# A change to a kernel

A Trainium2 kernel in raw Bass. Each change is traced through the code before it is run; then its result is given, and at the end why.

## The inputs

From the reference program:

~~~python
D_MODEL = 2048
BATCH = 1
SEQ = 256
DEPTH = 1
ATTN_HEAD_DIM = 128
ATTN_HEADS = D_MODEL // ATTN_HEAD_DIM
ATTN_WIDTH = ATTN_HEADS * ATTN_HEAD_DIM
MOBA_BLOCK = 256
MOBA_TOPK = 3
QUERY_CHUNK = 32
SSM_EXPAND = 2
SSM_INNER = SSM_EXPAND * D_MODEL
SSM_HEAD_DIM = 64
SSM_HEADS = SSM_INNER // SSM_HEAD_DIM
SSM_GROUPS = 8
SSM_STATE = 128
SSM_CONV = 4
SSM_CHUNK = 128
SSM_CONV_DIM = SSM_INNER + 2 * SSM_GROUPS * SSM_STATE
N_BRANCHES = 2
D_FF = 4 * D_MODEL
IN_SPLITS = (ATTN_WIDTH, ATTN_WIDTH, ATTN_WIDTH, SSM_INNER, SSM_CONV_DIM, SSM_HEADS, N_BRANCHES * D_MODEL)
IN_COLS = 3 * ATTN_WIDTH + SSM_INNER + SSM_CONV_DIM + SSM_HEADS + N_BRANCHES * D_MODEL
EPS = 1e-6
NEG_INF = -1e30
kernel_name = "hybrid_moba_ssd_gated_block"
_drawn_inputs = setup_inputs
def setup_inputs(seed: int = 0) -> dict:
    key = jax.random.key(seed)
    ks = jax.random.split(key, 18)
    f32 = jnp.float32
    def normal(k, shape, scale):
        return jax.random.normal(k, shape, f32) * scale
    x = normal(ks[0], (BATCH, SEQ, D_MODEL), 1.0)
    mix_norm_w = 1.0 + normal(ks[1], (DEPTH, D_MODEL), 0.02)
    w_in = normal(ks[2], (DEPTH, D_MODEL, IN_COLS), D_MODEL ** -0.5)
    q_norm_w = 1.0 + normal(ks[3], (DEPTH, ATTN_HEAD_DIM), 0.02)
    k_norm_w = 1.0 + normal(ks[4], (DEPTH, ATTN_HEAD_DIM), 0.02)
    conv_w = normal(ks[5], (DEPTH, SSM_CONV, SSM_CONV_DIM), SSM_CONV ** -0.5)
    conv_b = normal(ks[6], (DEPTH, SSM_CONV_DIM), 0.01)
    dt0 = jnp.exp(jax.random.uniform(ks[7], (DEPTH, SSM_HEADS), f32, math.log(1e-3), math.log(1e-1)))
    dt_bias = dt0 + jnp.log(-jnp.expm1(-dt0))
    a_log = jnp.log(jax.random.uniform(ks[8], (DEPTH, SSM_HEADS), f32, 1.0, 16.0))
    d_skip = 1.0 + normal(ks[9], (DEPTH, SSM_HEADS), 0.02)
    ssm_norm_w = 1.0 + normal(ks[10], (DEPTH, SSM_INNER), 0.02)
    w_attn_out = normal(ks[11], (DEPTH, ATTN_WIDTH, D_MODEL), ATTN_WIDTH ** -0.5)
    w_ssm_out = normal(ks[12], (DEPTH, SSM_INNER, D_MODEL), SSM_INNER ** -0.5)
    w_out = normal(ks[13], (DEPTH, D_MODEL, D_MODEL), D_MODEL ** -0.5)
    mlp_norm_w = 1.0 + normal(ks[14], (DEPTH, D_MODEL), 0.02)
    w_up = normal(ks[15], (DEPTH, D_MODEL, D_FF), D_MODEL ** -0.5)
    w_down = normal(ks[16], (DEPTH, D_FF, D_MODEL), D_FF ** -0.5)
    return {"x": x, "mix_norm_w": mix_norm_w, "w_in": w_in, "q_norm_w": q_norm_w, "k_norm_w": k_norm_w,
            "conv_w": conv_w, "conv_b": conv_b, "dt_bias": dt_bias, "a_log": a_log, "d_skip": d_skip,
            "ssm_norm_w": ssm_norm_w, "w_attn_out": w_attn_out, "w_ssm_out": w_ssm_out, "w_out": w_out,
            "mlp_norm_w": mlp_norm_w, "w_up": w_up, "w_down": w_down}
def setup_inputs(seed=0):
    import zlib
    import numpy as np
    out = dict(_drawn_inputs(seed))
    spreads = {}
    factors = {'mix_norm_w': 3.267,
     'q_norm_w': 8.0,
     'k_norm_w': 8.0,
     'conv_b': 7.886,
     'd_skip': 200.0,
     'ssm_norm_w': 16.128,
     'mlp_norm_w': 10.126}
    for name, (base, spread) in spreads.items():
        noise = np.random.default_rng([zlib.crc32(name.encode()), seed]).standard_normal(out[name].shape)
        drawn = base * np.exp(spread * noise) if base else spread * noise
        out[name] = __import__('jax').numpy.asarray(drawn.astype(out[name].dtype))
    for name, factor in factors.items():
        out[name] = (out[name] * factor).astype(out[name].dtype)
    return out
~~~

## The kernel

This version passes the check below. Parts that the changes do not touch are left out, as marked.

~~~python
import concourse.bass as bass
from concourse import mybir
from contextlib import ExitStack
D = 2048
T = 256
P = 128
NTOK = T // P
HD = 128
NH = D // HD
INNER = 2 * D
SHD = 64
SNH = INNER // SHD
# ... lines 13 to 22 left out
COLS = 512
KT = D // P
UK = 2
US = KT // UK
# ... lines 27 to 32 left out
B_GATE = 40
B_SSM = 44
B_OUT = 52
B_MLP = 56
def build(nc, x, mix_norm_w, w_in, q_norm_w, k_norm_w, conv_w, conv_b, dt_bias, a_log, d_skip, ssm_norm_w,
          w_attn_out, w_ssm_out, w_out, mlp_norm_w, w_up, w_down, out):
# ... lines 39 to 44 stand in the diff
    x, w_in, w_attn_out, w_ssm_out = x[0], w_in[0], w_attn_out[0], w_ssm_out[0]
    w_out, w_up, w_down, out = w_out[0], w_up[0], w_down[0], out[0]
    ctx = ExitStack()
    with ctx:
        BASE = 16512
        KB = 1024
        at = {"RAW": 0, "HI": 16 * KB, "LO": 32 * KB, "A": 48 * KB, "B": 80 * KB, "C": 112 * KB, "D": 144 * KB,
              "E": 164 * KB, "W": 180 * KB}
        def sb(name, region, off, shape, dt=f32):
            return nc.alloc_sbuf_tensor_at(name, shape, dt, offset=BASE + at[region] + off)
# ... lines 55 to 64 left out
        hT_hi = sb("hT_hi", "B", 0, [P, KT, T], f32r)
        hT_lo = sb("hT_lo", "B", 16 * KB, [P, KT, T], f32r)
# ... lines 67 to 78 left out
        fT_hi = sb("fT_hi", "C", 0, [P, KT, T], f32r)
        fT_lo = sb("fT_lo", "C", 16 * KB, [P, KT, T], f32r)
# ... lines 81 to 92 left out
        arow = sb("arow", "W", 8 * KB, [P, HG, P])
        M = sb("M", "W", 0, [P, HG, P])
        zs = sb("zs", "W", 4 * KB, [P, NTOK, COLS])
        xf = sb("xf", "W", 12 * KB, [P, HG, SHD])
        xd = sb("xd", "W", 14 * KB, [P, HG, SHD])
        yoff = sb("yoff", "W", 16 * KB, [P, HG, SHD])
        BTg = sb("BTg", "W", 18 * KB, [P, T])
        CTg = sb("CTg", "W", 19 * KB, [P, T])
        cb01 = sb("cb01", "W", 20 * KB, [P, P])
        cbm = sb("cbm", "W", 20 * KB + 512, [P, P])
        dtT = sb("dtT", "W", 0, [P, T])
        la = sb("la", "W", 1 * KB, [P, NTOK, SNH])
        y_st = [sb(f"y_st{i}", "W", 4 * KB * i, [P, NTOK, GW]) for i in range(2)]
        blank = sb("blank", "W", 4 * KB, [P, P])
# ... lines 107 to 112 stand in the diff
            for s in shape[1:]:
                n *= s
            t = sb(name, "W", woff[0], shape, dt)
            woff[0] += -(-n // 32) * 32
            return t
        ident = small("ident", [P, P])
        tri = small("tri", [P, P])
        strict = small("strict", [P, P])
        tri_mid = sb("tri_mid", "W", 13 * KB, [P, P])
# ... lines 122 to 138 left out
        acumT = sb("acumT", "W", 12 * KB, [P, T])
# ... lines 140 to 150 left out
        assert BASE + at["W"] + woff[0] <= 229344, (woff[0], 229344 - BASE - at["W"])
# ... lines 152 to 156 left out
        ps = [ctx.enter_context(nc.psum_tensor(f"ps{i}", [P, 512], f32)) for i in range(8)]
        SETS = [(ps[0], ps[1]), (ps[2], ps[3]), (ps[4], ps[5])]
        def sem(name):
            return ctx.enter_context(nc.semaphore(name))
# ... lines 161 to 255 left out
        x_again = sem("x_again")
        h_sq = sem("h_sq")
        h_T = sem("h_T")
        hT_hi_done = sem("hT_hi_done")
        hT_lo_done = sem("hT_lo_done")
        hsum_done = sem("hsum_done")
# ... lines 262 to 268 stand in the diff
        last_tile0 = sem("last_tile0")
        last_tile1 = sem("last_tile1")
        stored = sem("stored")
        def fp(ap):
            return ap.bitcast(f32)
        def over(ap, axis, n):
            a = ap.unsqueeze(axis)
            shape = list(a.shape)
            shape[axis] = n
            return a.to_broadcast(shape)
        def heads(ap, n):
            return ap.rearrange("p (h d) -> p h d", h=n)
        def later(n):
            return not (isinstance(n, int) and n == 0)
        block = ctx.enter_context(nc.Block())
        @block.sync
        def _(sp):
            def load_block(b, w, row0, col0):
                for s in range(SLOTS if isinstance(b, int) and b == 0 else 0, US):
# ... lines 288 to 309 left out
            with sp.Fori(1, 4) as g:
# ... lines 311 to 313 left out
            with sp.Fori(0, 4) as m:
                load_block(B_CONV + m, w_in, 0, XBC0 + INNER + m * COLS)
            with sp.Fori(0, 8) as m:
                load_block(B_CONV + 4 + m, w_in, 0, XBC0 + m * COLS)
            def load_rows(n, g, c):
                if later(n):
# ... lines 320 to 335 left out
            with sp.Fori(2, 5) as j1:
                ssd_loads(j1)
            with sp.Fori(0, 4) as j:
                load_block(B_GATE + j, w_in, 0, GATE0 + D + j * COLS)
            with sp.Fori(0, 4) as j:
                load_block(B_SSM + 2 * j, w_ssm_out, 0, j * COLS)
                load_block(B_SSM + 2 * j + 1, w_ssm_out, D, j * COLS)
            with sp.Fori(0, 4) as j:
                load_block(B_OUT + j, w_out, 0, j * COLS)
            with sp.Fori(0, 4) as q:
                with sp.Fori(0, 4) as u:
                    load_block(B_MLP + 8 * q + u, w_up, 0, q * D + u * COLS)
                with sp.Fori(0, 4) as d:
# ... lines 349 to 359 left out
        def _(pe):
            mm = nc.tensor.matmul
            def transpose(dst, src):
                return nc.tensor.transpose(dst, src, ident[:, :])
            def first_unit(hi, lo):
                for kk in range(UK):
# ... lines 366 to 371 left out
                    for t in range(NTOK):
                        last = mm(SETS[0][t][:, :], hi[:, kk, t * P:(t + 1) * P], wlo[0][:, kk, :], start=False,
                                  stop=False)
                last.then_inc(unit_used, 1)
            def stream(b, k, uses, hi, lo, kt0=0, ready=None, after=None, first=None, from_unit=0):
                if later(uses):
                    pe.wait_ge(set_free[k], uses)
                for s in range(from_unit, US):
                    if ready:
                        ready(s)
# ... lines 382 to 384 left out
                    for t in range(NTOK):
                        for kk in range(UK):
# ... lines 387 to 392 left out
                            last = mm(dst, xl, whi[sl][:, kk, :], start=False, stop=(s == US - 1 and kk == UK - 1))
                        if first and t == 0 and s == US - 1:
                            last.then_inc(first, 1)
                    last.then_inc(unit_used, 1)
                    for f in (after or {}).get(s, ()):
# ... lines 398 to 406 left out
            def x_transposes(i):
                def f():
# ... lines 409 to 411 left out
                    for kk in range(2):
                        for t in range(NTOK):
                            kt = 2 * i + kk
                            last = transpose(ps[x_bank(i, kk)][:, kk * T + t * P:kk * T + (t + 1) * P],
                                             x_in[:, t, kt * P:(kt + 1) * P])
                    last.then_inc(x_T, 1)
# ... lines 418 to 422 left out
                def f():
                    pe.wait_ge(normed, 2 * n + 2)
                    if later(n):
                        pe.wait_ge(probT_ready, n)
                    transpose(ps[7][:, P:2 * P], prob[:, 0:P])
                    transpose(ps[7][:, 2 * P:3 * P], prob[:, P:2 * P])
                    transpose(ps[7][:, 0:P], prob[:, 2 * P:3 * P]).then_inc(p_T, 1)
# ... lines 430 to 452 left out
                def f():
                    if later(n):
                        pe.wait_ge(aT_lo_done, n)
                    mm(ps[6][:, 0:T], qT[:, hh, P:T], kT[:, hh, :], start=True, stop=True)
                    mm(ps[6][:, T:T + P], qT[:, hh, 0:P], kT[:, hh, 0:P], start=True, stop=True).then_inc(scores, 1)
                return f
            def qk_transposes(g):
                def f():
                    for i, (st, (ba, bb)) in enumerate(((q_st, SETS[0]), (k_st, SETS[1]))):
                        pe.wait_ge(qk_normed, 2 * g + i + 1)
                        pe.wait_ge(set_free[i], g + 1)
                        for hh in range(4):
                            for t in range(NTOK):
                                o = (hh % 2) * T + t * P
                                last = transpose((ba, bb)[hh // 2][:, o:o + P], st[:, t, hh * HD:(hh + 1) * HD])
                        last.then_inc(qk_T, 1)
                return f
            def par_transposes():
# ... lines 471 to 474 left out
                for i in range(2):
                    last = nc.tensor.transpose(ps[4][:, 128 * (i + 1):128 * (i + 1) + 96], prow[0:96, 1 + i, :],
                                               ident[0:96, 0:96])
                last.then_inc(par_T, 1)
            def dt_matmuls():
# ... lines 480 to 484 left out
                for kt in range(1, KT):
                    last = mm(ps[6][:, 0:T], dtw_hl[:, kt, :], xT_hi[:, kt, :], start=False, stop=(kt == KT - 1))
                last.then_inc(dt_mm, 1)
            def dt_transposes():
                pe.wait_ge(dtT_ready, 1)
                for t in range(NTOK):
                    last = transpose(ps[7][:, t * P:(t + 1) * P], dtT[:, t * P:(t + 1) * P])
                last.then_inc(dt_back, 1)
            def decay_matmuls():
# ... lines 494 to 499 left out
                for c in range(NTOK):
                    last = mm(ps[6][0:SNH, T + c * P:T + (c + 1) * P], la[:, c, :], tri_mid[:, :], start=True,
                              stop=True)
                last.then_inc(dec_mm, 1)
# ... lines 504 to 508 left out
            stream(B_QKV, 0, 0, xT_hi, xT_lo, ready=lambda s: pe.wait_ge(xT_lo_done, 2 * s + 2), after=a, from_unit=1)
# ... lines 510 to 524 left out
            def conv_T(m, i, staged, backs):
                def f():
# ... lines 527 to 533 left out
                    for c in range(4):
                        for t in range(NTOK):
                            o = (c % 2) * T + t * P
                            last = transpose(ps[4 + c // 2][:, o:o + P], c_st[i][:, t, c * P:(c + 1) * P])
                    last.then_inc(c_T, 1)
                return f
            def conv_back(m, src):
                def f():
                    pe.wait_ge(c_silu, m + 1)
                    for t in range(NTOK):
                        for c in range(4):
                            last = transpose(ps[4 + t][:, c * P:(c + 1) * P], src[:, c, t * P:(t + 1) * P])
                    last.then_inc(c_back, 1)
# ... lines 547 to 555 left out
            stream(B_CONV, 0, 4, xT_hi, xT_lo, after=a[0])
            pe.wait_ge(qkT_ready, 8)
            stream(B_CONV + 1, 1, 4, xT_hi, xT_lo, after=conv_after(0, 0, 5, 0, more=a[1]))
            stream(B_CONV + 2, 0, 5, xT_hi, xT_lo, after=conv_after(1, 1, 5, 0, more=a[2]))
            stream(B_CONV + 3, 1, 5, xT_hi, xT_lo, after=conv_after(2, 0, 6, 0))
            stream(B_CONV + 4, 0, 6, xT_hi, xT_lo, after=conv_after(3, 1, 6, 0))
            with pe.Fori(0, 3) as i:
                stream(B_CONV + 5 + 2 * i, 1, 6 + i, xT_hi, xT_lo, after=conv_after(4 + 2 * i, 0, 7 + i, 2 * i, cT))
                stream(B_CONV + 6 + 2 * i, 0, 7 + i, xT_hi, xT_lo, after=conv_after(5 + 2 * i, 1, 7 + i, 1 + 2 * i, cT))
            stream(B_CONV + 11, 1, 9, xT_hi, xT_lo, after=conv_after(10, 0, 10, 6, cT))
            def ssd_off(n, g):
                def f():
                    pe.wait_ge(xf_ready, n)
                    pe.wait_ge(cb01_ready, g + 1)
                    if later(g):
                        pe.wait_ge(yo_done, g)
                    mm(ps[7][:, :], cb01[:, :], xd[:, :, :].rearrange("p h d -> p (h d)"), start=True,
                       stop=True).then_inc(off_mm, 1)
                return f
            def ssd_y(n, c, g):
                def f():
# ... lines 577 to 580 left out
                    for hh in range(HG):
                        last = mm(ps[6][:, hh * SHD:(hh + 1) * SHD], M[:, hh, :], xf[:, hh, :], start=True,
                                  stop=True)
                    last.then_inc(y_mm, 1)
                return f
            def ssd_after(n, c, g):
                def seg():
                    pe.wait_ge(g_copied, g + 1)
                    if later(n):
# ... lines 590 to 592 left out
                if later(n):
# ... lines 594 to 599 left out
            def ssd_blocks(j):
                b = B_SSD + 4 * j
                stream(b, 0, 10 + 2 * j, xT_hi, xT_lo, after=ssd_after(4 * j, 0, 2 * j))
                stream(b + 1, 1, 10 + 2 * j, xT_hi, xT_lo, after=ssd_after(4 * j + 1, 1, 2 * j))
                stream(b + 2, 0, 11 + 2 * j, xT_hi, xT_lo, after=ssd_after(4 * j + 2, 0, 2 * j + 1))
                stream(b + 3, 1, 11 + 2 * j, aT_hi, aT_lo, after=ssd_after(4 * j + 3, 1, 2 * j + 1))
            ssd_blocks(0)
            with pe.Fori(1, 4) as j:
                ssd_blocks(j)
            def y_transposes(G, i):
                def f():
                    pe.wait_ge(y_copied, G + 1)
                    for c in range(4):
                        for t in range(NTOK):
                            o = (c % 2) * T + t * P
                            last = transpose(ps[4 + 2 * i + c // 2][:, o:o + P], y_st[i][:, t, c * P:(c + 1) * P])
                    last.then_inc(y_T, 1)
                return f
            with pe.Fori(0, 2) as i:
                for k in range(2):
                    jb = 2 * i + k
                    G = 2 * jb
                    stream(B_GATE + jb, k, 18 + i, xT_hi, xT_lo,
                           after={2: [y_transposes(G, 0)], 6: [y_transposes(G + 1, 1)]})
            def m_transposes(j):
                def f():
                    pe.wait_ge(m_ready, j + 1)
                    if later(j):
                        pe.wait_ge(gT_lo_done, 2 * j)
                    for c in range(4):
                        for t in range(NTOK):
                            o = (c % 2) * T + t * P
                            last = transpose(ps[4 + c // 2][:, o:o + P], m_st[:, t, c * P:(c + 1) * P])
                    last.then_inc(m_T, 1)
                return f
            stream(B_SSM, 0, 20, sT_hi, sT_lo, ready=lambda s: pe.wait_ge(sT_lo_done, 2 * s + 2))
            stream(B_SSM + 1, 1, 20, sT_hi, sT_lo, kt0=KT, ready=lambda s: pe.wait_ge(sT_lo_done, KT + 2 * s + 2))
            def ssm_out(j):
                stream(B_SSM + 2 * j, 0, 20 + j, sT_hi, sT_lo, after={3: [m_transposes(j - 1)]})
                stream(B_SSM + 2 * j + 1, 1, 20 + j, sT_hi, sT_lo, kt0=KT)
            ssm_out(1)
            with pe.Fori(2, 4) as j:
                ssm_out(j)
            def h_transposes(j):
                def f():
                    pe.wait_ge(set_free[j % 2], 25 + j // 2)
                    ba = 6 if j % 2 == 0 else 4
# ... lines 647 to 650 left out
                    for c in range(4):
                        for t in range(NTOK):
                            o = (c % 2) * T + t * P
                            last = transpose(ps[ba + c // 2][:, o:o + P],
                                             h[:, t, j * COLS + c * P:j * COLS + (c + 1) * P])
                    last.then_inc(h_T, 1)
                return f
            def merged_ready(s):
                if s == 0:
                    pe.wait_ge(gT_lo_done, 6)
                if s == 6:
                    pe.wait_ge(gT_lo_done, 8)
# ... lines 663 to 681 stand in the diff
                if s == 6:
                    pe.wait_ge(hT_lo_done, KT)
            def mlp(q):
# ... lines 685 to 700 stand in the diff
            with pe.Fori(1, 4) as q:
                mlp(q)
        @block.scalar
        def _(act):
            A = nc.scalar.activation
            def split(b, s):
# ... lines 707 to 709 left out
                if not (isinstance(b, int) and b == 0 and s < SLOTS):
                    act.wait_ge(unit_used, US * b + s - SLOTS + 1)
                A(whi[s % SLOTS][:, :, :], raw[s % SLOTS][:, :, :], ACT.Copy).then_inc(hi_ready, 1)
            def steps(b, work=None, last=False, early=None):
                for s in range(US):
                    for f in (early or {}).get(s, ()):
                        f()
                    if not (last and s + LEAD >= US):
# ... lines 718 to 728 left out
            A(gss[:, :], ident[:, 0:2], ACT.Copy)
            act.wait_ge(mix_T, 1)
            A(par[:, 0:KT], ps[0][:, 0:KT], ACT.Copy).then_inc(mix_ready, 1)
            act.wait_ge(mix_ready, 1)
            def x_hi(i):
                def f(kks=(0, 1)):
                    act.wait_ge(x_T, i + 1)
                    for kk in kks:
                        kt = 2 * i + kk
                        A(xT_hi[:, kt, :], ps[x_bank(i, kk)][:, kk * T:(kk + 1) * T], ACT.Copy,
                          scale=par[:, MIX_C + kt:MIX_C + kt + 1]).then_inc(xT_hi_done, 1)
# ... lines 740 to 742 left out
            A(whi[0][:, 0, :], raw[0][:, 0, :], ACT.Copy).then_inc(half_hi, 1)
            x_hi(0)((1,))
            act.wait_ge(raw_in[0], 16)
            A(whi[0][:, 1, :], raw[0][:, 1, :], ACT.Copy).then_inc(hi_ready, 1)
# ... lines 747 to 752 left out
            def dtw_round():
                act.wait_ge(dtw_loaded, 16)
                A(dtw_hl[:, :, 0:SNH], dtw[:, :, :], ACT.Copy).then_inc(dtw_hi_done, 1)
            def par_copy():
                act.wait_ge(par_T, 1)
                A(par[:, MLP_C:CW_C], ps[4][:, 0:CW_C - MLP_C], ACT.Copy)
                A(par[:, CW_C:CW_C + 96], ps[4][:, 128:224], ACT.Copy)
                A(par[:, CW_C + 96:NPAR], ps[4][:, 256:352], ACT.Copy).then_inc(par_ready, 1)
            def evac_qk(g, i, st):
                def f():
                    block_done(B_QKV + 3 * g + i)
                    if isinstance(g, int) and g == 0:
# ... lines 765 to 767 left out
                    A(st[:, 0, :], SETS[i][0][:, :], ACT.Copy, scale=rstd1[:, 0:1])
                    A(st[:, 1, :], SETS[i][1][:, :], ACT.Copy, scale=rstd1[:, 1:2]).then_inc(set_free[i], 1)
                return f
            def evac_v(g):
                def f():
                    block_done(B_QKV + 3 * g + 2)
                    if later(g):
                        act.wait_ge(pv, 4 * g)
                    A(v_st[:, 0, :], SETS[2][0][:, :], ACT.Copy, scale=rstd1[:, 0:1])
                    A(v_st[:, 1, :], SETS[2][1][:, :], ACT.Copy, scale=rstd1[:, 1:2]).then_inc(set_free[2], 1)
                return f
            def evac_qkT(g):
                def f():
                    for i, (dst, w) in enumerate(((qT, QN_C), (kT, KN_C))):
                        act.wait_ge(qk_T, 2 * g + i + 1)
                        act.wait_ge(const_ready, 2)
                        if later(g):
                            act.wait_ge(scores, 4 * g)
                        A(dst[:, 0:2, :], heads(SETS[i][0][:, :], 2), ACT.Copy, scale=par[:, w:w + 1])
                        A(dst[:, 2:4, :], heads(SETS[i][1][:, :], 2), ACT.Copy, scale=par[:, w:w + 1]) \
                            .then_inc(qkT_ready, 1)
                return f
            def at_exp(n):
                def f():
                    act.wait_ge(maxed, 2 * n + 2)
                    if later(n):
                        act.wait_ge(normed, 2 * n)
                    A(prob[:, 0:T], prob[:, 0:T], ACT.Exp, bias=negmax[:, 0:1], accum_out=psum_[:, 0:1])
                    A(prob[:, T:T + P], prob[:, T:T + P], ACT.Exp, bias=negmax[:, 1:2],
                      accum_out=psum_[:, 1:2]).then_inc(expd, 1)
                return f
            def at_copy(n):
                def f():
                    act.wait_ge(p_T, n + 1)
                    if later(n):
                        act.wait_ge(pv, n)
                    A(probT[:, :], ps[7][:, 0:3 * P], ACT.Copy).then_inc(probT_ready, 1)
                return f
            def at_hi(n):
                def f():
                    act.wait_ge(pv, n + 1)
                    A(aT_hi[:, bass.ds(n, 1), :].rearrange("p a t -> p (a t)"), ps[6][:, 0:T], ACT.Copy) \
                        .then_inc(aT_hi_done, 1)
# ... lines 811 to 820 left out
            def dt_chain():
                act.wait_ge(dt_back, 1)
                act.wait_ge(rstd1_ready, 1)
                for t in range(NTOK):
                    A(dts[0][:, t, :], ps[7][:, t * P:t * P + SNH], ACT.Copy, scale=rstd1[:, t:t + 1])
                    i = A(dts[6][:, t, :], ps[7][:, t * P + SNH:(t + 1) * P], ACT.Copy, scale=rstd1[:, t:t + 1])
# ... lines 827 to 833 left out
            def dtT_copy():
                act.wait_ge(dt_mm, 1)
                A(dtT[:, :], ps[6][:, 0:T], ACT.Copy).then_inc(dtT_ready, 1)
# ... lines 837 to 858 left out
            def conv_evac(m, k, i):
                def f():
                    block_done(B_CONV + m)
                    if not (isinstance(m, int) and m < 2):
                        act.wait_ge(c_T, m - 1)
                    A(c_st[i][:, 0, :], SETS[k][0][:, :], ACT.Copy, scale=rstd1[:, 0:1])
                    A(c_st[i][:, 1, :], SETS[k][1][:, :], ACT.Copy, scale=rstd1[:, 1:2]).then_inc(set_free[k], 1)
# ... lines 866 to 879 left out
                def f():
                    act.wait_ge(c_tap, 12 * m + 12)
                    A(dst, cacc[:, :, :], ACT.Silu).then_inc(c_silu, 1)
                return f
            def conv_out(m):
                def f():
                    g = m - 4
                    act.wait_ge(c_back, g + 1)
                    A(xs[:, bass.ds(g, 1), 0, :].rearrange("p a n -> p (a n)"), ps[4][:, :], ACT.Copy)
                    A(xs[:, bass.ds(g, 1), 1, :].rearrange("p a n -> p (a n)"), ps[5][:, :], ACT.Copy) \
                        .then_inc(c_out, 1)
# ... lines 891 to 906 left out
            with act.Fori(0, 3) as i:
# ... lines 908 to 911 left out
                def f():
                    act.wait_ge(seg_done, n + 1)
                    A(M[:, :, :], M[:, :, :], ACT.Exp).then_inc(dec_done, 1)
                return f
            def z_sigmoid(b, g):
                def f():
                    block_done(b)
                    if later(g):
                        act.wait_ge(yz_done, g)
                        act.wait_ge(ysq_done, 2 * g)
                    for t in range(NTOK):
                        A(zs[:, t, :], SETS[0][t][:, :], ACT.Sigmoid, scale=rstd1[:, t:t + 1]).then_inc(z_sig, 1)
                return f
            def agate(b, j):
                def f():
                    block_done(b)
                    for t in range(NTOK):
                        i = A(merged[:, t, bass.ds(j * COLS, COLS)], SETS[1][t][:, :], ACT.Sigmoid,
                              scale=rstd1[:, t:t + 1])
                    i.then_inc(set_free[1], 1)
                return f
            def y_squares(g):
                def f():
                    act.wait_ge(yz_done, g + 1)
                    if later(g):
                        act.wait_ge(yrs_done, g)
                    for t in range(NTOK):
                        A(zs[:, t, :], xs[:, bass.ds(g, 1), t, :].rearrange("p a n -> p (a n)"), ACT.Square,
                          accum_out=gss[:, t:t + 1]).then_inc(ysq_done, 1)
                return f
            def ssd_blocks(j):
# ... lines 943 to 945 left out
                if later(j):
# ... lines 947 to 954 left out
            with act.Fori(1, 4) as j:
                ssd_blocks(j)
            def sgate_evac(b, k, j):
                def f():
                    block_done(b)
                    for t in range(NTOK):
                        i = A(sgate[:, t, bass.ds(j * COLS, COLS)], SETS[k][t][:, :], ACT.Sigmoid,
                              scale=rstd1[:, t:t + 1])
                    i.then_inc(set_free[k], 1)
                return f
            def s_hi(G, i):
                def f():
                    act.wait_ge(y_T, G + 1)
                    for c in range(4):
                        A(sT_hi[:, bass.ds(4 * G + c, 1), :].rearrange("p a t -> p (a t)"),
                          ps[4 + 2 * i + c // 2][:, (c % 2) * T:(c % 2 + 1) * T], ACT.Copy,
                          scale=sw[i][:, c:c + 1]).then_inc(sT_hi_done, 1)
                return f
            with act.Fori(0, 2) as i:
# ... lines 974 to 977 left out
            def half_evac(j):
                def f():
                    block_done(B_SSM + 2 * j)
                    if later(j):
                        act.wait_ge(m_step, 3 * j)
                    for t in range(NTOK):
                        i = A(s_half[:, t, :], SETS[0][t][:, :], ACT.Copy)
                    i.then_inc(set_free[0], 1)
                return f
            def g_hi(j):
                def f():
                    act.wait_ge(m_T, j + 1)
                    for i in range(2):
                        A(gT_hi[:, bass.ds(4 * j + 2 * i, 2), :], heads(ps[4 + i][:, :], 2), ACT.Copy) \
                            .then_inc(gT_hi_done, 1)
# ... lines 993 to 995 left out
            with act.Fori(1, 4) as j:
# ... lines 997 to 1002 left out
                def f():
                    act.wait_ge(set_free[j % 2], 25 + j // 2)
                    act.wait_ge(h_sq, 2 * j)
                    for t in range(NTOK):
                        A(zs[:, t, :], h[:, t, j * COLS:(j + 1) * COLS], ACT.Square,
                          accum_out=hss[:, t, j:j + 1]).then_inc(h_sq, 1)
                return f
            def h_hi(j):
                def f():
                    act.wait_ge(h_T, j + 1)
                    ba = 6 if j % 2 == 0 else 4
                    for c in range(4):
                        kt = 4 * j + c
                        A(hT_hi[:, kt, :], ps[ba + c // 2][:, (c % 2) * T:(c % 2 + 1) * T], ACT.Copy,
                          scale=par[:, MLP_C + kt:MLP_C + kt + 1]).then_inc(hT_hi_done, 1)
                return f
            steps(B_OUT, {2: [g_hi(3), reload_x]})
            for j in range(1, 4):
                steps(B_OUT + j, {1: [h_squares(j - 1)], 2: [h_hi(j - 1)]})
            def relu(b, k, n):
# ... lines 1023 to 1041 stand in the diff
                for u in range(4):
                    w = {7: [relu(b + u, u % 2, 4 * q + u)]}
# ... lines 1044 to 1052 stand in the diff
            with act.Fori(1, 3) as q:
                mlp(q)
            mlp(3, end=True)
            act.wait_ge(set_free[1], 42)
            act.dma_start(out[P:T, 3 * COLS + T:4 * COLS], h[:, 1, 3 * COLS + T:4 * COLS]).then_inc(stored, 16)
        @block.vector
        def _(dve):
            V = nc.vector
            def split(b, s):
                if s >= US:
                    b, s = b + 1, s - US
                dve.wait_ge(hi_ready, US * b + s + 1)
                V.tensor_tensor(wlo[s % SLOTS][:, :, :], raw[s % SLOTS][:, :, :], fp(whi[s % SLOTS][:, :, :]),
                                ALU.subtract).then_inc(lo_ready, 1)
            def steps(b, work=None, last=False, early=None):
                for s in range(US):
                    for f in (early or {}).get(s, ()):
                        f()
                    if not (last and s + LEAD >= US):
# ... lines 1072 to 1078 left out
            def x_lo(i):
                def f(kks=(0, 1)):
                    for kk in kks:
                        kt = 2 * i + kk
                        dve.wait_ge(xT_hi_done, 2 * i + 2 if i else kk + 1)
                        V.scalar_tensor_tensor(xT_lo[:, kt, :], ps[x_bank(i, kk)][:, kk * T:(kk + 1) * T],
                                               par[:, MIX_C + kt:MIX_C + kt + 1], fp(xT_hi[:, kt, :]), ALU.mult,
                                               ALU.subtract).then_inc(xT_lo_done, 1)
# ... lines 1087 to 1089 left out
            V.tensor_tensor(wlo[0][:, 0, :], raw[0][:, 0, :], fp(whi[0][:, 0, :]), ALU.subtract).then_inc(half_lo, 1)
            x_lo(0)((1,))
            dve.wait_ge(hi_ready, 1)
            V.tensor_tensor(wlo[0][:, 1, :], raw[0][:, 1, :], fp(whi[0][:, 1, :]), ALU.subtract).then_inc(lo_ready, 1)
# ... lines 1094 to 1096 left out
            def dtw_rest():
                dve.wait_ge(dtw_hi_done, 1)
                V.tensor_tensor(dtw_hl[:, :, SNH:2 * SNH], dtw[:, :, :], fp(dtw_hl[:, :, 0:SNH]), ALU.subtract) \
# ... lines 1100 to 1143 left out
            def qk_sums(g, i):
                def f():
                    n = 2 * g + i
                    dve.wait_ge(qk_sq, n + 1)
                    if later(n):
# ... lines 1149 to 1154 left out
                def f():
                    n = 2 * g + i
                    dve.wait_ge(qk_rstd, n + 1)
                    v = st[:, :, :].rearrange("p t (h d) -> p (t h) d", d=HD)
                    V.tensor_tensor(v, v, over(rqk[:, :], 2, HD), ALU.mult).then_inc(qk_normed, 1)
                return f
            def at_bias(n, hh):
                def f():
                    dve.wait_ge(scores, n + 1)
                    if hh == 0:
                        dve.wait_ge(slope_done, (n // 4 if isinstance(n, int) else slope_group[0]) + 1)
                    if later(n):
# ... lines 1167 to 1179 left out
                def f():
                    dve.wait_ge(expd, n + 1)
                    V.reciprocal(pinv[:, :], psum_[:, :]).then_inc(inv_done, 1)
                    dve.wait_ge(inv_done, n + 1)
                    V.tensor_scalar(prob[:, 0:T], prob[:, 0:T], pinv[:, 0:1], None, ALU.mult).then_inc(normed, 1)
                    V.tensor_scalar(prob[:, T:T + P], prob[:, T:T + P], pinv[:, 1:2], None, ALU.mult) \
                        .then_inc(normed, 1)
                return f
            def at_lo(n):
                def f():
                    dve.wait_ge(aT_hi_done, n + 1)
                    V.tensor_tensor(aT_lo[:, bass.ds(n, 1), :].rearrange("p a t -> p (a t)"), ps[6][:, 0:T],
                                    fp(aT_hi[:, bass.ds(n, 1), :].rearrange("p a t -> p (a t)")),
                                    ALU.subtract).then_inc(aT_lo_done, 1)
# ... lines 1194 to 1255 left out
            def ssd_seg(n, c, g):
                def f():
# ... lines 1258 to 1260 left out
                    V.tensor_tensor(M[:, :, :], arow[:, :, :], over(acum[:, c, bass.ds(g * HG, HG)], 2, P),
                                    ALU.subtract).then_inc(seg_raw, 1)
# ... lines 1263 to 1266 left out
                def f():
                    dve.wait_ge(cb_mm, n + 1)
                    V.tensor_tensor(cbm[:, :], ps[6][:, 0:P], tri[:, :], ALU.mult).then_inc(cbm_done, 1)
                    if c == 0:
                        if later(g):
                            dve.wait_ge(off_mm, g)
                        V.tensor_copy(cb01[:, :], ps[6][:, P:T]).then_inc(cb01_ready, 1)
                return f
            def ssd_M(n):
                def f():
                    dve.wait_ge(cbm_done, n + 1)
                    dve.wait_ge(dec_done, n + 1)
                    V.tensor_tensor(M[:, :, :], M[:, :, :], over(cbm[:, :], 1, HG), ALU.mult) \
                        .then_inc(M_ready, 1)
                return f
            def ssd_y(n, c, g):
                def f():
# ... lines 1284 to 1286 left out
                    if c == 1:
                        dve.wait_ge(off_mm, g + 1)
                        V.tensor_tensor(yoff[:, :, :], heads(ps[7][:, :], HG),
# ... lines 1290 to 1296 left out
                def f():
                    for t in range(NTOK):
                        dve.wait_ge(z_sig, 2 * g + 2)
                        i = V.scalar_tensor_tensor(zs[:, t, :], SETS[0][t][:, :], rstd1[:, t:t + 1], zs[:, t, :],
                                                   ALU.mult, ALU.mult)
                    i.then_inc(set_free[0], 1)
                return f
            def y_gated(g, k):
                def f():
                    dve.wait_ge(y_done, g + 1)
                    dve.wait_ge(set_free[0], 11 + g)
                    v = xs[:, bass.ds(g, 1), :, :].rearrange("p a t n -> p (a t) n")
                    V.tensor_tensor(v, v, zs[:, :, :], ALU.mult).then_inc(yz_done, 1)
                return f
            def y_norm(g):
                def f():
                    dve.wait_ge(ysq_done, 2 * g + 2)
                    if later(g):
# ... lines 1315 to 1322 left out
                def f():
                    block_done(b)
                    dve.wait_ge(set_free[1], 11 + 2 * j)
                    for t in range(NTOK):
                        v = merged[:, t, bass.ds(j * COLS, COLS)]
                        i = V.tensor_tensor(v, v, SETS[1][t][:, :], ALU.mult)
                    i.then_inc(set_free[1], 1)
                return f
            def ssd_blocks(j):
# ... lines 1332 to 1334 left out
                if later(j):
# ... lines 1336 to 1347 left out
            with dve.Fori(1, 4) as j:
                ssd_blocks(j)
            def s_lo(G, i):
                def f():
                    for half in range(2):
                        dve.wait_ge(sT_hi_done, 4 * G + 2 * half + 2)
                        for cc in range(2):
                            c = 2 * half + cc
                            V.scalar_tensor_tensor(
                                sT_lo[:, bass.ds(4 * G + c, 1), :].rearrange("p a t -> p (a t)"),
                                ps[4 + 2 * i + half][:, cc * T:(cc + 1) * T], sw[i][:, c:c + 1],
                                fp(sT_hi[:, bass.ds(4 * G + c, 1), :].rearrange("p a t -> p (a t)")),
                                ALU.mult, ALU.subtract).then_inc(sT_lo_done, 1)
                return f
            with dve.Fori(0, 4) as jb:
                steps(B_GATE + jb, {2: [s_lo(2 * jb, 0)], 6: [s_lo(2 * jb + 1, 1)]})
            def merge_ssm(j):
                def f():
                    block_done(B_SSM + 2 * j + 1)
                    dve.wait_ge(set_free[0], 21 + j)
                    if later(j):
# ... lines 1369 to 1377 left out
            def g_lo(j):
                def f():
                    for i in range(2):
                        dve.wait_ge(gT_hi_done, 2 * j + i + 1)
                        V.tensor_tensor(gT_lo[:, bass.ds(4 * j + 2 * i, 2), :], heads(ps[4 + i][:, :], 2),
                                        fp(gT_hi[:, bass.ds(4 * j + 2 * i, 2), :]), ALU.subtract) \
                            .then_inc(gT_lo_done, 1)
# ... lines 1385 to 1387 left out
            with dve.Fori(1, 4) as j:
# ... lines 1389 to 1399 left out
            def h_lo(j):
                def f():
                    ba = 6 if j % 2 == 0 else 4
                    for half in range(2):
                        dve.wait_ge(hT_hi_done, 4 * j + 2 * half + 2)
                        for cc in range(2):
                            kt = 4 * j + 2 * half + cc
                            V.scalar_tensor_tensor(hT_lo[:, kt, :], ps[ba + half][:, cc * T:(cc + 1) * T],
                                                   par[:, MLP_C + kt:MLP_C + kt + 1], fp(hT_hi[:, kt, :]),
                                                   ALU.mult, ALU.subtract).then_inc(hT_lo_done, 1)
                return f
            steps(B_OUT, {2: [g_lo(3)], 7: [h_add(0)]})
            for j in range(1, 4):
                steps(B_OUT + j, {2: [h_lo(j - 1)], 7: [h_add(j)]})
            def h_mean():
                dve.wait_ge(h_sq, 8)
# ... lines 1416 to 1429 stand in the diff
                    if last:
                        dve.wait_ge(t0_used, 4)
                        v = h[:, 0, d * COLS:(d + 1) * COLS]
                        V.tensor_tensor(v, v, SETS[d % 2][0][:, :], ALU.add).then_inc(last_tile0, 1)
                        block_done(B_MLP + 8 * q + 4 + d)
                        v = h[:, 1, d * COLS:d * COLS + T]
# ... lines 1436 to 1441 left out
                        v = h[:, t, d * COLS:(d + 1) * COLS]
                        i = V.tensor_tensor(v, v, SETS[d % 2][t][:, :], ALU.add)
                    i.then_inc(set_free[d % 2], 1)
                return f
            def mlp(q, end=False):
# ... lines 1447 to 1456 stand in the diff
            with dve.Fori(1, 3) as q:
                mlp(q)
            mlp(3, end=True)
        @block.gpsimd
        def _(pool):
            G = nc.gpsimd
# ... lines 1463 to 1473 left out
            G.tensor_tensor(tri_mid[:, :], tri[:, :], tri[:, P // 2 - 1:P // 2].to_broadcast([P, P]), ALU.subtract) \
# ... lines 1475 to 1506 left out
            def qk_work(g, i, st):
                n = 2 * g + i
                pool.wait_ge(set_free[i], g + 1)
                if later(n):
# ... lines 1511 to 1514 left out
                if later(n):
# ... lines 1516 to 1520 left out
            with pool.Fori(1, 4) as g:
                qk_work(g, 0, q_st)
                qk_work(g, 1, k_st)
            def conv_par(m, cb_):
                if later(m):
# ... lines 1526 to 1532 left out
            with pool.Fori(0, 8) as m:
                conv_par(4 + m, m)
            def ssd(n, c, g):
                if later(n):
                    pool.wait_ge(y_mm, n)
                xg = heads(xs[:, bass.ds(g, 1), c, :].rearrange("p a n -> p (a n)"), HG)
# ... lines 1539 to 1548 left out
            def y_rstd(g):
                pool.wait_ge(yms_done, g + 1)
                if later(g):
# ... lines 1552 to 1557 left out
            def ssd_groups(j):
                ssd(4 * j, 0, 2 * j)
                if later(j):
# ... lines 1561 to 1567 left out
            with pool.Fori(1, 4) as j:
# ... lines 1569 to 1578 left out
            with pool.Fori(1, 4) as j:
# ... lines 1580 to 1588 left out
            with pool.Fori(0, 4) as q:
                for u in range(4):
                    pool.wait_ge(set_free[u % 2], 27 + 4 * q + u // 2)
                    G.tensor_tensor(r_st[:, :, :], r_st[:, :, :], r_st[:, :, :], ALU.mult).then_inc(r_ready, 1)
# ... lines 1593 to 1608 left out
~~~

## The check

Each version is built for the chip and then run in the instruction-level simulator with its race detector on. The run must end, and the outputs must be finite and agree with the reference within bounds. A version can fail by a data race, a semaphore race, a deadlock, NaN or inf, wrong values, a read of memory that it has not written, or a refusal by the build. The simulator fills memory that was never written with NaN and refuses most reads of bytes that still belong to an earlier tile.

## Change 1, to the kernel above

~~~diff
--- before.py
+++ after.py
@@ -39,6 +39,7 @@
     f32 = mybir.dt.float32
     f32r = mybir.dt.float32r
     i32 = mybir.dt.int32
+    u16 = mybir.dt.uint16
     ALU = mybir.AluOpType
     ACT = mybir.ActivationFunctionType
     AX = mybir.AxisListType
@@ -107,6 +108,11 @@
         s_half = sb("s_half", "W", 0, [P, NTOK, COLS])
         m_st = sb("m_st", "W", 8 * KB, [P, NTOK, COLS])
         r_st = sb("r_st", "W", 0, [P, NTOK, COLS])
+        r_words = sb("r_words", "W", 0, [P, NTOK * COLS, 2], u16)
+        r_half = sb("r_half", "W", 4 * KB, [P, 2, NTOK, COLS], u16)
+        f_half = sb("f_half", "W", 8 * KB, [P, 2, 4, T], u16)
+        f_st = sb("f_st", "W", 12 * KB, [P, 4, T])
+        f_words = sb("f_words", "W", 12 * KB, [P, 4 * T, 2], u16)
         woff = [21 * KB]
         def small(name, shape, dt=f32):
             n = 4
@@ -262,7 +268,9 @@
         hms_done = sem("hms_done")
         rstd2_ready = sem("rstd2_ready")
         r_ready = sem("r_ready")
-        r_T = sem("r_T")
+        r_halved = sem("r_halved")
+        r_turned = sem("r_turned")
+        f_joined = sem("f_joined")
         fT_hi_done = sem("fT_hi_done")
         fT_lo_done = sem("fT_lo_done")
         t0_used = sem("t0_used")
@@ -663,19 +671,6 @@
             stream(B_OUT, 0, 24, gT_hi, gT_lo, ready=merged_ready, after={2: [m_transposes(3)]})
             for j in range(1, 4):
                 stream(B_OUT + j, j % 2, 24 + j // 2, gT_hi, gT_lo, after={2: [h_transposes(j - 1)]})
-            def r_transposes(q, u):
-                def f():
-                    n = 4 * q + u
-                    pe.wait_ge(r_ready, n + 1)
-                    ba = 4 + 2 * (u % 2)
-                    if not (isinstance(n, int) and n < 2):
-                        pe.wait_ge(fT_lo_done, 2 * n - 2)
-                    for c in range(4):
-                        for t in range(NTOK):
-                            o = (c % 2) * T + t * P
-                            last = transpose(ps[ba + c // 2][:, o:o + P], r_st[:, t, c * P:(c + 1) * P])
-                    last.then_inc(r_T, 1)
-                return f
             def h_ready(s):
                 if s == 0:
                     pe.wait_ge(hT_lo_done, 12)
@@ -685,16 +680,15 @@
                 b = B_MLP + 8 * q
                 for u in range(4):
                     if later(q) or u:
-                        stream(b + u, u % 2, 26 + 4 * q + u // 2, hT_hi, hT_lo,
-                               after={3: [r_transposes(q, u - 1)]} if u else None)
+                        stream(b + u, u % 2, 26 + 4 * q + u // 2, hT_hi, hT_lo)
                     else:
                         stream(b, 0, 26, hT_hi, hT_lo, ready=h_ready, after={1: [h_transposes(3)]})
                 def ff_ready(s):
                     if s == 0:
-                        pe.wait_ge(fT_lo_done, 8 * q + 6)
+                        pe.wait_ge(fT_lo_done, 4 * q + 3)
                     if s == 6:
-                        pe.wait_ge(fT_lo_done, 8 * q + 8)
-                stream(b + 4, 0, 28 + 4 * q, fT_hi, fT_lo, ready=ff_ready, after={3: [r_transposes(q, 3)]})
+                        pe.wait_ge(fT_lo_done, 4 * q + 4)
+                stream(b + 4, 0, 28 + 4 * q, fT_hi, fT_lo, ready=ff_ready)
                 for d in range(1, 4):
                     stream(b + 4 + d, d % 2, 28 + 4 * q + d // 2, fT_hi, fT_lo, first=t0_used if d == 3 else None)
             mlp(0)
@@ -1023,19 +1017,32 @@
                 def f():
                     block_done(b)
                     if later(n):
-                        act.wait_ge(r_T, n)
+                        act.wait_ge(r_halved, n)
                     else:
                         act.wait_ge(rstd2_ready, 1)
                     for t in range(NTOK):
                         i = A(r_st[:, t, :], SETS[k][t][:, :], ACT.Relu, scale=rstd2[:, t:t + 1])
                     i.then_inc(set_free[k], 1)
                 return f
+            def r_turn(n):
+                def f():
+                    act.wait_ge(r_ready, n + 1)
+                    if later(n):
+                        act.wait_ge(r_turned, 64 * n)
+                    A(r_half[:, :, :, :].rearrange("p a t n -> p a (t n)"), r_words[:, :, :].rearrange("p n a -> p a n"),
+                      ACT.Copy).then_inc(r_halved, 1)
+                    act.wait_ge(r_halved, n + 1)
+                    if later(n):
+                        act.wait_ge(f_joined, n)
+                    for a in range(2):
+                        for t in range(NTOK):
+                            act.dma_start_transpose(f_half[:, a, :, t * P:(t + 1) * P], r_half[:, a, t, :]) \
+                                .then_inc(r_turned, 16)
+                return f
             def f_hi(n, u):
                 def f():
-                    act.wait_ge(r_T, n + 1)
-                    for i in range(2):
-                        A(fT_hi[:, 4 * u + 2 * i:4 * u + 2 * i + 2, :], heads(ps[4 + 2 * (u % 2) + i][:, :], 2),
-                          ACT.Copy).then_inc(fT_hi_done, 1)
+                    act.wait_ge(f_joined, n + 1)
+                    A(fT_hi[:, 4 * u:4 * u + 4, :], f_st[:, :, :], ACT.Copy).then_inc(fT_hi_done, 1)
                 return f
             def mlp(q, end=False):
                 b = B_MLP + 8 * q
@@ -1044,9 +1051,10 @@
                     if not later(q) and u == 0:
                         w[1] = [h_hi(3), h_squares(3)]
                     if u:
-                        w[3] = [f_hi(4 * q + u - 1, u - 1)]
+                        w[0] = [r_turn(4 * q + u - 1)]
+                        w[4] = [f_hi(4 * q + u - 1, u - 1)]
                     steps(b + u, w)
-                steps(b + 4, {3: [f_hi(4 * q + 3, 3)]})
+                steps(b + 4, {0: [r_turn(4 * q + 3)], 4: [f_hi(4 * q + 3, 3)]})
                 for d in range(1, 4):
                     steps(b + 4 + d, last=end and d == 3)
             mlp(0)
@@ -1416,14 +1424,19 @@
                 V.tensor_reduce(hs2[:, :], hss[:, :, :], AX.X, ALU.add).then_inc(hsum_done, 1)
                 dve.wait_ge(hsum_done, 1)
                 V.tensor_scalar(hs2[:, :], hs2[:, :], 1.0 / D, EPS, ALU.mult, ALU.add).then_inc(hms_done, 1)
+            def f_join(n):
+                def f():
+                    dve.wait_ge(r_turned, 64 * n + 64)
+                    if later(n):
+                        dve.wait_ge(fT_lo_done, n)
+                    V.tensor_copy(f_words[:, :, :].rearrange("p n a -> p a n"),
+                                  f_half[:, :, :, :].rearrange("p a c t -> p a (c t)")).then_inc(f_joined, 1)
+                return f
             def f_lo(n, u):
                 def f():
-                    for i in range(2):
-                        dve.wait_ge(fT_hi_done, 2 * n + i + 1)
-                        V.tensor_tensor(fT_lo[:, 4 * u + 2 * i:4 * u + 2 * i + 2, :],
-                                        heads(ps[4 + 2 * (u % 2) + i][:, :], 2),
-                                        fp(fT_hi[:, 4 * u + 2 * i:4 * u + 2 * i + 2, :]), ALU.subtract) \
-                            .then_inc(fT_lo_done, 1)
+                    dve.wait_ge(fT_hi_done, n + 1)
+                    V.tensor_tensor(fT_lo[:, 4 * u:4 * u + 4, :], f_st[:, :, :], fp(fT_hi[:, 4 * u:4 * u + 4, :]),
+                                    ALU.subtract).then_inc(fT_lo_done, 1)
                 return f
             def h_down(q, d, last=False):
                 def f():
@@ -1447,10 +1460,10 @@
                 b = B_MLP + 8 * q
                 for u in range(4):
                     if later(q) or u:
-                        steps(b + u, {3: [f_lo(4 * q + u - 1, u - 1)]} if u else None)
+                        steps(b + u, {3: [f_join(4 * q + u - 1)], 4: [f_lo(4 * q + u - 1, u - 1)]} if u else None)
                     else:
                         steps(b, {1: [h_lo(3)], 2: [h_mean]})
-                steps(b + 4, {3: [f_lo(4 * q + 3, 3)], 7: [h_down(q, 0)]})
+                steps(b + 4, {3: [f_join(4 * q + 3)], 4: [f_lo(4 * q + 3, 3)], 7: [h_down(q, 0)]})
                 for d in range(1, 4):
                     steps(b + 4 + d, {7: [h_down(q, d, end and d == 3)]}, last=end and d == 3)
             mlp(0)
~~~

### Trace

1. Hunks in order.
- Header: adds `u16`.
- Buffers: adds `r_words` (W+0), `r_half` (W+4K), `f_half` (W+8K), `f_st` and `f_words` (both W+12K).
- Semaphores: `r_T` goes; `r_halved`, `r_turned`, `f_joined` come.
- PE: `r_transposes` and its two hooks go (banks 4 to 7); `ff_ready` counts become 4q+3 and 4q+4.
- ACT: `relu` waits `r_halved`; `r_turn` is new (a copy and four transposing DMAs); `f_hi` is one copy from `f_st`; hooks at steps 0 and 4.
- DVE: `f_join` is new; `f_lo` is one subtraction; hooks at steps 3 and 4.

2. Sizes and aliases. `r_st` is 2·512·4 = 4096 bytes, and `r_words` 1024·2·2 = 4096 bytes at the same place. `r_half` is 2·2·512·2 = 4096, covering 4K to 8K. `f_half` is 2·4·256·2 = 4096, covering 8K to 12K. `f_st` is 4·256·4 = 4096, covering 12K to 16K, with `f_words` on the same bytes. All end below `woff = [21 * KB]`, so the total does not grow.

3. Who still owns those bytes? 4K to 8K is `zs`, last written by `h_squares(3)` in the first MLP block. `relu` for n=0 waits `rstd2_ready`, behind `h_mean`, which waits `h_sq` 8, the completion of all eight squares. `r_turn(0)` waits `r_ready` 1, which follows that relu. 8K to 12K is `m_st`, last read by `m_transposes(3)`; `g_hi(3)` waits `m_T`, long before on ACT. 12K to 16K held `xf`, `xd`, `acumT` and `tri_mid`, all from SSD or earlier. Lines 55 to 92 are partly left out, so another resident of W cannot be excluded, but no printed name lives there in the MLP.

4. Are the operands legal? The ACT copy reads `r_words` as [2 halves, 1024, step 2] u16 and writes u16 in SBUF. ScalarE computes in fp32, and a 16-bit integer is below 2^24, so Copy is exact. The DVE `tensor_copy` u16 to u16 has the same argument. Starts are multiples of 2 bytes. Neither touches PSUM, so the narrow-write rule for PSUM does not apply. The squares are non-negative, and a u16 view holds no NaN pattern as a float.

5. Is the DMA transpose legal? The Trainium skill's DMA page wants HWDGE, an SBUF destination, 2-byte elements, partitions in multiples of 16 and 32-byte alignment. ACT is an HWDGE issuer; the destination is `f_half`; the dtype is u16; 128 partitions. Base 16512 = 32·516; W and 8K are multiples of 32; t·P·2 = 256 bytes and c steps 512 bytes. The page's row names bf16 and fp16 beside "2-byte", and the Trainium skill does not say whether u16 is refused; the operation moves bytes. The input is [128, 512] and the output [128, 4, 128]. The Trainium skill does not give this call's shape rule; taking 512 columns as four blocks of 128 is the natural meaning. This remains the main doubt.

6. Two transposing streams at once? All four DMAs are issued by ACT, which is one stream. The other printed DMAs are plain, and the page says a transpose next to ordinary DMAs needs nothing. No collision.

7. Is the data placed right? `r_half[tok, a, t, col]` transposes to `f_half[p, a, c, t*128+tok]` with col = c·128+p. `f_words` then gets index n = c·256 + t·128 + tok with half a innermost, which as f32 is `f_st[p, c, t*128+tok]`. `fT_hi[:, 4*u + c, :]` wants feature (4u+c)·128+p. The removed PE code put the same tile c at column (c%2)·256 + t·128. They match, halves kept in order.

8. `r_turned` counts. Each round adds 4·16 = 64. n=0: `f_join` waits 64. n=1: ACT waits 64 before the copy, so no DMA of round 1 starts before round 0 has fully landed; `f_join(1)` waits 128. n=7: 448 and 512. n=15: 960 and 1024. Four DMAs share a semaphore, but only the full total is ever waited on, so no partial count can satisfy it.

9. Reuse of each buffer.
- `r_st`: `relu(n)` waits `r_halved` ≥ n, which is `r_turn(n-1)`'s copy, and that copy waited `r_ready` n, Pool's square. Closed for n=1, 4 and 15.
- `r_half`: overwritten after `r_turned` ≥ 64n, so the DMAs have read it; they are issued after `act.wait_ge(r_halved, n + 1)`, a completion wait.
- `f_half`: the DMA waits `f_joined` ≥ n, so `f_join(n-1)` has read it.
- `f_st`: `f_join(n)` waits `fT_lo_done` ≥ n. That is `f_lo(n-1)`, which itself waited `fT_hi_done` n, so both readers are done.
- DVE reads its own `f_st` in `f_lo` after `fT_hi_done` n+1, which follows `f_joined` n+1. No bare same-engine read-after-write.

10. `fT_hi` and `fT_lo` against PE's down-projection reads of the previous q. `f_hi(4q, 0)` runs in block b+1, after `relu` of block b passed `block_done(b)`. MATMULs complete in program order, so the earlier down blocks have finished. `f_lo` follows `fT_hi_done`. Ordered.

11. Do the removed PE hooks leave a dangling wait? `r_T` was waited on by `relu` and `f_hi`, both rewritten. Old `fT_lo_done` waits of 8q+6 and 8q+8 counted two per n; now one per n gives 4q+3 and 4q+4. Units s=0 to 5 use kt 0 to 11, u=0 to 2; s=6 starts kt 12, u=3. Correct for q=0 (3, 4) and q=3 (15, 16). Banks 4 and 5 keep `h_transposes(3)` and its readers, with no later writer.

12. Can it lock? ACT in block u+1, step 0 waits `r_ready`, which needs only Pool, and Pool needs only the relu already issued (`set_free` 27+4q+u//2). It then waits `f_joined` n, set in DVE's earlier block at step 3, whose `hi_ready` counts ACT has passed. ACT step 4 waits DVE's step 3, which needs `hi_ready` only through ACT's step 3. DVE step 4 needs `f_hi`, which ACT reaches.
In block b+4, PE stops at s=6 until `f_lo(4q+3)`. By then six units are used, and ACT's step-4 split needs 4+LEAD−SLOTS+1 of them. LEAD and SLOTS are left out; with LEAD not above SLOTS that is at most 5. The last `r_turn(15)` sits in block b+4 of `mlp(3, end=True)`, where all steps run. No cycle appears.

13. Semaphore sources: `r_halved` comes only from ACT, `f_joined` only from DVE, `r_turned` only from ACT's DMAs. Two more semaphores in total; the overall number is not printed, so it cannot be summed against the limit.

14. Weighing. Buffers, counts, reuse and layout all close on printed lines. The riskiest new access is the four-block transposing DMA into `f_half`; its order is closed by `dve.wait_ge(r_turned, 64 * n + 64)`, while its accepted shape and u16 dtype rest on a builder not shown. The forecast is a pass, with a build refusal the likeliest alternative.

Verdict before the run: it passes the check (chance of passing: 73 in 100).

### Result

The version read memory that it had not written, or went out of bounds.

~~~text
RuntimeError: Attempt to read data for sbuf tensor r_words_115 (id: 72) accessed memory that's potentially conflicting with
  - r_st_114 (line 55, 
~~~

## Trying a fix

The message says that a read through `r_words_115`, id 72, touched bytes that may conflict with `r_st_114`; "line 55" belongs to `r_st_114`, and the text is cut after it. `r_st` and `r_words` are separate allocations at W+0, each 4096 bytes. `relu` and Pool's square write through `r_st`; then the ACT copy in `r_turn` reads through `r_words`, which nothing wrote. The semaphore wait on `r_ready` orders the accesses but does not make the second allocation own the bytes. The change's `r_words` allocation set this off. A repair must read the same tensor as u16, so `r_words` becomes a bitcast of `r_st`. The same slip stands reversed at W+12K: `f_join` writes `f_words`, while `f_hi` and `f_lo` read `f_st`. Changing both definitions keeps the data route.

~~~diff
--- before.py
+++ after.py
@@ -109,9 +109,9 @@
         m_st = sb("m_st", "W", 8 * KB, [P, NTOK, COLS])
         r_st = sb("r_st", "W", 0, [P, NTOK, COLS])
-        r_words = sb("r_words", "W", 0, [P, NTOK * COLS, 2], u16)
+        r_words = r_st[:, :, :].rearrange("p t n -> p (t n)").bitcast(u16)
         r_half = sb("r_half", "W", 4 * KB, [P, 2, NTOK, COLS], u16)
         f_half = sb("f_half", "W", 8 * KB, [P, 2, 4, T], u16)
         f_st = sb("f_st", "W", 12 * KB, [P, 4, T])
-        f_words = sb("f_words", "W", 12 * KB, [P, 4 * T, 2], u16)
+        f_words = f_st[:, :, :].rearrange("p c t -> p (c t)").bitcast(u16)
         woff = [21 * KB]
         def small(name, shape, dt=f32):
@@ -1030,5 +1030,5 @@
                     if later(n):
                         act.wait_ge(r_turned, 64 * n)
-                    A(r_half[:, :, :, :].rearrange("p a t n -> p a (t n)"), r_words[:, :, :].rearrange("p n a -> p a n"),
+                    A(r_half[:, :, :, :].rearrange("p a t n -> p a (t n)"), r_words.rearrange("p (n a) -> p a n", a=2),
                       ACT.Copy).then_inc(r_halved, 1)
                     act.wait_ge(r_halved, n + 1)
@@ -1430,5 +1430,5 @@
                     if later(n):
                         dve.wait_ge(fT_lo_done, n)
-                    V.tensor_copy(f_words[:, :, :].rearrange("p n a -> p a n"),
+                    V.tensor_copy(f_words.rearrange("p (n a) -> p a n", a=2),
                                   f_half[:, :, :, :].rearrange("p a c t -> p a (c t)")).then_inc(f_joined, 1)
                 return f
~~~

Both u16 views now belong to the tensors that hold the data, so each reader names the written allocation. Each flattened row has 1024 fp32 values; its bitcast should have 2048 u16 values and split into two strided halves as before. No space or semaphore count changes. The new risk is a bitcast that does not scale the last dimension. The blocked shape of the DMA transpose, which the first fault hid, remains the larger doubt. Chance of passing: 70 in 100.

The patched version passed the check.

The run confirms that both u16 views read and write under the names that own the bytes, and that the last dimension scales as forecast. Addresses, bytes, waits and arithmetic stay the same, so the patch quiets the check and mends no data error; it gives up no overlap and no part of the change. The `f_st` hunk was not tested alone, and the patched version was not run on a chip.

## Why change 1 failed

The deciding rule is the check's own: most reads of bytes that still belong to an earlier tile are refused, and the ACT copy's read through `r_words` was. The run shows that declaring a second tensor at the same place does not lift it, and that a bitcast of the owning tensor satisfies it. In the passing kernel `r_transposes` read `r_st` under its own name.

By the code a chip would likely not be harmed here: the waits order the Pool square before the copy. That is not run.

The trace in hindsight. Step 2 set down the overlap and passed over it: "`r_words` 1024·2·2 = 4096 bytes at the same place". It counted size and stopped. Step 3 asked "Who still owns those bytes?" only of 4K to 8K, 8K to 12K and 12K to 16K, and left out W+0, where the new read is. Step 9 closed `r_st` and `f_st` on ordering alone, taking two tensor names over one address as one buffer.

A search for `r_words` in the change finds a declaration and one read. The existing `fp(ap)` helper already shows the other way: it reinterprets by `bitcast`, on the owner. Step 14's claim that buffers "all close on printed lines" was therefore false.

Step 5 put the main doubt on the shape and the u16 dtype of the transposing DMA. The patched version keeps both and passes the check, so the build accepts them and the simulator's values agree; what a chip does with them was not run. The counts in steps 8 and 11 recount correctly.

To carry over. When a change declares a second tensor at an occupied SBUF address to reinterpret its bytes, look for a write under the very name that is read: this simulator refuses most reads through the alias even when semaphores order them, while a bitcast of the owning tensor passed.
